# A change to a kernel

A Trainium2 kernel in Tile for eight cores. Each change is traced through the code before it is run; then its result is given, and at the end why.

## The inputs

From the reference program:

~~~python
D_MODEL = 1024
BATCH = 1
SEQ = 512
DEPTH = 1
HEAD_DIM = 64
MEM_LEN = 256
GRID_W = 64
NA_HEADS = D_MODEL // (2 * HEAD_DIM)
NA_WIN_ROWS = 8
NA_WIN_COLS = 16
DIL_PAIRS = ((128, 1), (512, 4), (2048, 16))
DIL_GROUPS = len(DIL_PAIRS)
DIL_HEADS_PER_GROUP = D_MODEL // (4 * HEAD_DIM)
DIL_HEADS = DIL_GROUPS * DIL_HEADS_PER_GROUP
DIL_BLOCK = 128
MEM_HEADS = 4
T5_BUCKETS = 32
T5_MAX_DIST = 1024
N_GROUPS = 4
EXPERTS_PER_GROUP = 8
N_EXPERTS = N_GROUPS * EXPERTS_PER_GROUP
TOP_K = 2
D_EXPERT = D_MODEL // 2
MOE_BLOCK = 256
EPS = 1e-6
NEG_INF = -1e30
NA_W = NA_HEADS * HEAD_DIM
DIL_W = DIL_HEADS * HEAD_DIM
DIL_OUT_W = DIL_HEADS_PER_GROUP * HEAD_DIM
MEM_W = MEM_HEADS * HEAD_DIM
IN_COLS = 3 * NA_W + 3 * DIL_W + MEM_W
MIX_W = NA_W + DIL_OUT_W + MEM_W
IN_SPLITS = (NA_W, 2 * NA_W, 3 * NA_W, 3 * NA_W + DIL_W, 3 * NA_W + 2 * DIL_W, 3 * NA_W + 3 * DIL_W)
kernel_name = 'hybrid_natten_dilated_memory_hmoe_encoder'
_drawn_inputs = setup_float32
def setup_float32(seed: int = 0) -> dict:
    key = jax.random.key(0)
    ks = jax.random.split(key, 18)
    f32 = jnp.float32
    def nrm(k, shape, sc):
        return jax.random.normal(k, shape, f32) * sc
    L = DEPTH
    return {
        'x': nrm(ks[0], (BATCH, SEQ, D_MODEL), 1.0),
        'mem': nrm(ks[1], (BATCH, MEM_LEN, D_MODEL), 1.0),
        'g_mix': 1.0 + nrm(ks[2], (L, D_MODEL), 0.02),
        'w_in': nrm(ks[3], (L, D_MODEL, IN_COLS), D_MODEL ** -0.5),
        'qk_gain': 1.0 + nrm(ks[4], (L, 3, 2, HEAD_DIM), 0.02),
        'na_rpb': nrm(ks[5], (L, NA_HEADS, 2 * NA_WIN_ROWS - 1, 2 * NA_WIN_COLS - 1), 0.1),
        't5_table': nrm(ks[6], (T5_BUCKETS, DIL_HEADS), 0.1),
        'g_mem': 1.0 + nrm(ks[7], (L, D_MODEL), 0.02),
        'w_mem_kv': nrm(ks[8], (L, D_MODEL, 2 * MEM_W), D_MODEL ** -0.5),
        'w_out': nrm(ks[9], (L, MIX_W, D_MODEL), MIX_W ** -0.5),
        'g_ffn': 1.0 + nrm(ks[10], (L, D_MODEL), 0.02),
        'w_r1': nrm(ks[11], (L, D_MODEL, N_GROUPS), D_MODEL ** -0.5),
        'b_r1': nrm(ks[12], (L, N_GROUPS), 0.01),
        'w_r2': nrm(ks[13], (L, D_MODEL, N_EXPERTS), D_MODEL ** -0.5),
        'b_r2': nrm(ks[14], (L, N_EXPERTS), 0.01),
        'w1': nrm(ks[15], (L, N_EXPERTS, D_MODEL, D_EXPERT), D_MODEL ** -0.5),
        'w3': nrm(ks[16], (L, N_EXPERTS, D_MODEL, D_EXPERT), D_MODEL ** -0.5),
        'w2': nrm(ks[17], (L, N_EXPERTS, D_EXPERT, D_MODEL), D_EXPERT ** -0.5),
    }
def setup_float32(seed=0):
    import zlib
    import numpy as np
    out = dict(_drawn_inputs(seed))
    spreads = {}
    factors = {'g_mix': 3.76,
     'qk_gain': 4.464,
     'na_rpb': 2.933,
     't5_table': 3.163,
     'g_mem': 8.0,
     'b_r1': 23.648,
     'b_r2': 31.448,
     'g_ffn': 8.0}
    for name, (base, spread) in spreads.items():
        noise = np.random.default_rng([zlib.crc32(name.encode()), seed]).standard_normal(out[name].shape)
        drawn = base * np.exp(spread * noise) if base else spread * noise
        out[name] = jnp.asarray(drawn.astype(out[name].dtype))
    for name, factor in factors.items():
        out[name] = (out[name] * factor).astype(out[name].dtype)
    return out
def setup_inputs():
    return {k: jnp.asarray(v).astype(jnp.bfloat16) for k, v in setup_float32(0).items()}
~~~

## The kernel

This version passes the check below. Parts that the changes do not touch are left out, as marked.

~~~python
import math
import ml_dtypes
import numpy as np
from concourse import bass, mybir
F32 = mybir.dt.float32
BF = mybir.dt.bfloat16
F16 = mybir.dt.float16
I32 = mybir.dt.int32
SYNC = mybir.DependencyInfo(mybir.DependencyClass.Sync, mybir.DependencyReason.DATA)
AF = mybir.ActivationFunctionType
OP = mybir.AluOpType
AX = mybir.AxisListType
AP = bass.AP
EPS = 1e-6
NEG = -1e30
GROUPS = [list(range(8))]
ALL = ("core_a", "core_b", "hbm")
def input_shard_spec():
    return {
        "w1": (None, ALL, None, None),
        "w3": (None, ALL, None, None),
        "w2": (None, ALL, None, None),
    }
def t5_bucket(rel):
    rel = np.asarray(rel)
    n = np.abs(rel)
    upper = (rel > 0).astype(np.int64) * 16
    nf = np.maximum(n, 1).astype(np.float32)
    large = 8 + (np.log(nf / np.float32(8)) / np.float32(math.log(1024 / 8)) * np.float32(8)).astype(np.int64)
    return upper + np.where(n < 8, n, np.minimum(large, 15))
def bias_onehots():
    oh = np.zeros((2, 33, 8, 256), np.float32)
    n = np.arange(-127, 128)
    for s in range(2):
        deltas = [-1, 0, 1] + ([1, 2, 3] if s == 0 else [-3, -2, -1])
        vecs = [(4 * n + dl, 64, 1) for dl in deltas] + [(4 * n, 256, 4), (4 * n, 1024, 16)]
        for v, (d, half, dil) in enumerate(vecs):
            ok = (np.abs(d) <= half) & (d % dil == 0)
            b = t5_bucket(d)
            idx = np.where(ok, b, 32)
            oh[s, idx, v, np.arange(255)] = 1.0
    return oh.reshape(2, 33, 2048)
def na_masks():
    i = np.arange(128)
    cc = 15 - i % 16
    m = np.zeros((128, 3, 2, 4, 8, 4), np.float32)
    j = np.arange(16)
    def window(c, kc):
        c0 = np.clip(c - 8, 0, 48)
        return np.where((kc[None, :] >= c0[:, None]) & (kc[None, :] < c0[:, None] + 16), 0.0, NEG)
# ... lines 51 to 54 left out
    return m.reshape(128, 768)
def consts():
    eye = np.eye(128, dtype=np.float32)
    tri = (np.arange(128)[:, None] <= np.arange(128)[None, :]).astype(np.float32)
    i = np.arange(128)
    permd, permn = np.zeros((128, 128), np.float32), np.zeros((128, 128), np.float32)
    permd[127 - ((i % 8) * 16 + (i // 8 - 2) % 16), i] = 1.0
    permn[(7 - i // 4 % 8) * 16 + 15 - (4 * (i // 32) + i % 4), i] = 1.0
    iota = np.broadcast_to(np.arange(1, 65, dtype=np.float32), (128, 64))
    return np.concatenate([eye, permd, permn, tri, np.ones((128, 128), np.float32), iota, na_masks()], axis=1)
def kernel(tc, ins, outs):
    nc = tc.nc
    V, S, T, G, Y = nc.vector, nc.scalar, nc.tensor, nc.gpsimd, nc.sync
    bf16 = ml_dtypes.bfloat16
    c16_d = nc.inline_tensor(consts().astype(bf16), name="c16")
    eye_d = nc.inline_tensor(np.eye(128, dtype=np.float32), name="eye32")
# ... lines 71 to 74 left out
    half_d = nc.inline_tensor(half, name="halves")
    ms_d = nc.dram_tensor("ms_scratch", [512], F32)
    tv_d = nc.dram_tensor("t5_scratch", [8 * 256], BF)
    rp_d = nc.dram_tensor("rpb_scratch", [512], BF)
    pid = Y.partition_id()
    s_y, j_y = pid % 2, pid // 2
    pid_g = G.partition_id()
    s_g, j_g = pid_g % 2, pid_g // 2
    pid_t = T.partition_id()
    s_t = pid_t % 2
    x_in, mem_in, w_in, wm_in = ins["x"][0], ins["mem"][0], ins["w_in"][0], ins["w_mem_kv"][0]
    import contextlib
    with contextlib.ExitStack() as es:
        P1 = es.enter_context(tc.sbuf_pool(name="persist", bufs=1))
        PS = es.enter_context(tc.psum_pool(name="psS", bufs=3))
        PT = es.enter_context(tc.psum_pool(name="psT", bufs=2))
        def ps_s(shape, dt=F32, name="sbank"):
            return PS.tile(shape, dt, name=name, tag="S")
        def ps_t(shape, dt=F32, name="tbank"):
            return PT.tile(shape, dt, name=name, tag="T")
        E1s = contextlib.ExitStack()
        E1 = E1s.enter_context(tc.sbuf_pool(name="early", bufs=1))
        W = E1s.enter_context(tc.sbuf_pool(name="work", bufs=2))
        R1s = contextlib.ExitStack()
        R1 = R1s.enter_context(tc.sbuf_pool(name="proj", bufs=1, side="right"))
        w1s = P1.tile([128, 4, 8, 512], BF, name="w1s")
        w3s = P1.tile([128, 4, 8, 512], BF, name="w3s")
        wo = P1.tile([128, 3, 4, 1024], BF, name="wo")
        wz = P1.tile([128, 512], BF, name="wz")
        V.memset(wz[:], 0.0)
        def warm(n, after=None):
            lhs = wz[:, 0:64]
            if after is not None:
                g = W.tile([128, 64], BF, name="gatew")
                rows = after.shape[0]
                G.memset(g[:], 0.0)
                G.tensor_copy(out=g[0:rows, 0:1], in_=after)
                lhs = g[:]
            wp = ps_t([64, 512])
            for _ in range(n):
                T.matmul(wp[:], lhsT=lhs, rhs=wz[:], start=True, stop=True)
        c16 = P1.tile([128, 1472], BF, name="c16")
        x = R1.tile([128, 4, 1024], BF, name="x")
        wd = R1.tile([128, 8, 10, 64], BF, name="wd")
        wn = R1.tile([128, 8, 3, 64], BF, name="wn")
        eye = P1.tile([128, 128], F32, name="eye")
        gx = P1.tile([128, 8], BF, name="gx")
        gm = P1.tile([128, 8], BF, name="gm")
        gf = P1.tile([128, 8], BF, name="gf")
        S.dma_start(out=c16[:, 0:128], in_=c16_d[:, 0:128])
        for c2 in range(2):
# ... lines 126 to 130 left out
            if c2 == 0:
                S.dma_start(out=gx[:], in_=ins["g_mix"][0].rearrange("(p k) -> p k", k=8))
        w_pk = w_in.rearrange("(p k) c -> p k c", k=8)
        for k in range(8):
            Y.dma_start(out=wd[:, k], in_=AP(w_pk.tensor, w_pk.offset + 1536 + 64 * j_y + 4096 * k, [[8 * 4096, 128], [256, 10], [1, 64]]))
        mm = R1.tile([128, 2, 1024], BF, name="mm")
        Y.dma_start(out=mm[:], in_=mem_in.rearrange("(b a) d -> a b d", a=128))
        wm = R1.tile([128, 8, 2, 64], BF, name="wm")
        for t in range(2):
            Y.dma_start(out=wm[:, :, t, :], in_=AP(wm_in.tensor, wm_in.offset + 64 * j_y + 256 * t, [[8 * 512, 128], [512, 8], [1, 64]]))
        for t in range(3):
            Y.dma_start(out=wn[:, :, t, :], in_=AP(w_pk.tensor, w_pk.offset + 64 * pid + 512 * t, [[8 * 4096, 128], [4096, 8], [1, 64]]))
        t5c = E1.tile([33, 3], BF, name="t5c")
        V.memset(t5c[:], NEG)
        rpz = E1.tile([1, 512], BF, name="rpz")
        V.memset(rpz[:], 0.0)
        toh = E1.tile([33, 2048], BF, name="toh")
        t5s = ins["t5_table"]
        G.dma_start(out=rpz[0:1, 8:473], in_=ins["na_rpb"][0][bass.ds(pid_g, 1)].rearrange("o r c -> o (r c)"))
        G.dma_start(out=toh[:], in_=oh_d[bass.ds(s_g, 1)].rearrange("o p c -> p (o c)"))
        G.dma_start(out=t5c[0:32, :], in_=AP(t5s.tensor if hasattr(t5s, "tensor") else t5s, j_g + 0, [[12, 32], [4, 3]]))
        G.dma_start(out=rp_d[:].unsqueeze(0), in_=rpz[:])
        G.dma_start(out=c16[:, 128:], in_=c16_d[:, 128:])
        idb, permd, permn, tri, ones, iota = (c16[:, o:o + n] for o, n in ((0, 128), (128, 128), (256, 128), (384, 128), (512, 128), (640, 64)))
        namask = c16[:, 704:1472].rearrange("p (v h x r c) -> p v h x r c", v=3, h=2, x=4, r=8)
        nraw = E1.tile([128, 256], BF, name="nraw")
        rpt = rp_d[:]
        G.dma_start(out=nraw[:, 0:249], in_=AP(rpt.tensor, rpt.offset, [[31, 8], [1, 16], [1, 249]]))
        hv = P1.tile([128, 2], F32, name="hv")
        G.dma_start(out=hv[:], in_=half_d[bass.ds(s_g, 1)].rearrange("o p c -> p (o c)"))
        t5v = E1.tile([1, 2048], BF, name="t5v")
        for c in range(4):
            t5p = ps_t([1, 512])
            if c < 3:
                T.matmul(t5p[:], lhsT=t5c[:, 0:1], rhs=toh[:, 512 * c:512 * c + 512], start=True, stop=True)
# ... lines 166 to 168 left out
            if c % 2:
                S.copy(out=t5v[:, 512 * c:512 * c + 512], in_=t5p[:])
            else:
                V.tensor_copy(out=t5v[:, 512 * c:512 * c + 512], in_=t5p[:])
        G.dma_start(out=tv_d[:].unsqueeze(0), in_=t5v[:])
        draw = E1.tile([128, 8, 128], BF, name="draw")
        tvt = tv_d[:]
        gains = P1.tile([128, 6], BF, name="gains")
        gsrc = ins["qk_gain"][0].rearrange("a b d -> d (a b)")
        for h in range(2):
            G.dma_start(out=gains[64 * h:64 * h + 64, :], in_=gsrc)
        G.dma_start(out=draw[:], in_=AP(tvt.tensor, tvt.offset, [[1, 128], [256, 8], [1, 128]]))
        G.dma_start(out=eye[:], in_=eye_d[:, :])
        G.dma_start(out=gm[:], in_=ins["g_mem"][0].rearrange("(p k) -> p k", k=8))
        G.dma_start(out=gf[:], in_=ins["g_ffn"][0].rearrange("(p k) -> p k", k=8))
        idh = P1.tile([128, 128], F16, name="idh")
        G.tensor_copy(out=idh[:], in_=idb)
        warm(12)
        gx32 = P1.tile([128, 8], F32, name="gx32")
        V.tensor_copy(out=gx32[:], in_=gx[:])
        gm32 = P1.tile([128, 8], F32, name="gm32")
        gf32 = P1.tile([128, 8], F32, name="gf32")
        xh = R1.tile([128, 8, 512], BF, name="xh")
        xl = R1.tile([128, 8, 512], BF, name="xl")
        xk = x[:].rearrange("a r (p k) -> a r k p", k=8)
        xts = [ps_s([128, 4, 512], BF) for _ in range(2)]
        for r2 in range(2):
            for k2 in range(2):
                for r in (2 * r2, 2 * r2 + 1):
                    for k in range(4):
                        T.transpose(xts[k2][:, k, 128 * r:128 * r + 128], xk[:, r, 4 * k2 + k, :], idb)
        for k2 in range(2):
            for k in range(4):
                kk = 4 * k2 + k
                xhv, xlv = (z[:, kk, :].rearrange("p (n c) -> p c n", c=4) for z in (xh, xl))
                xtv = xts[k2][:, k, :].rearrange("p (c n) -> p c n", c=4)
                S.activation(out=xhv, in_=xtv, func=AF.Copy, scale=gx32[:, kk:kk + 1])
                V.scalar_tensor_tensor(out=xlv, in0=xtv, scalar=gx32[:, kk:kk + 1], in1=xhv, op0=OP.mult, op1=OP.subtract)
        ms = E1.tile([128, 4], F32, name="ms")
        msa = E1.tile([128, 10], F32, name="msa")
        for r in range(4):
            junk = W.tile([128, 1024], BF, name="junk")
            S.activation(out=junk[:], in_=x[:, r, :], func=AF.Square, accum_out=ms[:, r:r + 1])
        G.dma_start(out=ms_d[:].rearrange("(p c) -> p c", c=4), in_=ms[:])
        G.dma_start(out=msa[:, 4:8], in_=ms_d[:].rearrange("(t p) -> p t", t=4))
        tmp4 = E1.tile([128, 4], F32, name="tmp4")
        V.tensor_scalar(out=tmp4[:, 0:2], in0=ms[:, 2:4], scalar1=hv[:, 1:2], scalar2=None, op0=OP.mult)
        V.tensor_scalar(out=tmp4[:, 2:4], in0=ms[:, 2:4], scalar1=hv[:, 0:1], scalar2=None, op0=OP.mult)
        V.scalar_tensor_tensor(out=msa[:, 0:2], in0=ms[:, 0:2], scalar=hv[:, 0:1], in1=tmp4[:, 0:2], op0=OP.mult, op1=OP.add)
        V.scalar_tensor_tensor(out=msa[:, 2:4], in0=ms[:, 0:2], scalar=hv[:, 1:2], in1=tmp4[:, 2:4], op0=OP.mult, op1=OP.add)
        offs = [2 * s_t, 2 * s_t + 1, 2 - 2 * s_t, 3 - 2 * s_t]
        def cls_lhs(xx, k, b):
            a = xx[:, k, :]
            return AP(a.tensor, a.offset + offs[b], [list(a.ap[0]), [4, 128]], dep_tracking_offset=a.offset)
        ua = ps_s([128, 2, 512])
        ub = ps_t([128, 4, 128])
        for k in range(8):
            for hl, xx in enumerate((xh, xl)):
                for b in range(2):
                    lhs = cls_lhs(xx, k, b)
# ... lines 229 to 232 left out
        V.tensor_copy(out=gm32[:], in_=gm[:])
        V.tensor_copy(out=gf32[:], in_=gf[:])
        mh = R1.tile([128, 8, 256], BF, name="mh")
        ml = R1.tile([128, 8, 256], BF, name="ml")
        mk = mm[:].rearrange("a r (p k) -> a r k p", k=8)
        mt = ps_s([128, 8, 256], BF)
        for r in range(2):
            for k in range(8):
                T.transpose(mt[:, k, 128 * r:128 * r + 128], mk[:, r, k, :], idb)
        for k in range(8):
            S.activation(out=mh[:, k, :], in_=mt[:, k, :], func=AF.Copy, scale=gm32[:, k:k + 1])
            V.scalar_tensor_tensor(out=ml[:, k, :], in0=mt[:, k, :], scalar=gm32[:, k:k + 1], in1=mh[:, k, :], op0=OP.mult, op1=OP.subtract)
        for r in range(2):
            junk = W.tile([128, 1024], BF, name="junk")
            S.activation(out=junk[:], in_=mm[:, r, :], func=AF.Square, accum_out=msa[:, 8 + r:9 + r])
        um = ps_t([128, 2, 128])
        for k in range(8):
            for hl, xx in enumerate((mh, ml)):
                for r in range(2):
                    T.matmul(um[:, r, :], lhsT=xx[:, k, 128 * r:128 * r + 128], rhs=wm[:, k].rearrange("p s c -> p (s c)"), start=(k == 0 and hl == 0 and r == 0), stop=(k == 7 and hl == 1), skip_group_check=True)
        un = ps_s([128, 2, 512])
        for t in (1, 2, 3, 0):
            for k in range(8):
                for hl, xx in enumerate((xh, xl)):
                    T.matmul(un[:, t // 2, 192 * (t % 2):192 * (t % 2) + 192], lhsT=xx[:, k, 128 * t:128 * t + 128], rhs=wn[:, k].rearrange("p s c -> p (s c)"), start=(k == 0 and hl == 0 and t in (1, 2)), stop=(k == 7 and hl == 1), skip_group_check=True)
        wo_in = ins["w_out"][0]
        chain = []
        def bulk(out, in_):
            d = Y.dma_start(out=out, in_=in_)
            if len(chain) >= 3:
                tc.add_manual_dep(d.ins, chain[-3].ins.name, SYNC, reason="few in flight")
            chain.append(d)
        for k2 in range(2):
# ... lines 266 to 275 left out
        w2s = R2.tile([128, 4, 4, 1024], BF, name="w2s")
        for e in range(4):
            for m2 in range(2):
                bulk(w2s[:, e, 2 * m2:2 * m2 + 2], ins["w2"][0][e].rearrange("(p m) d -> p m d", m=4)[:, 2 * m2:2 * m2 + 2])
        wr = P1.tile([128, 8, 36], BF, name="wr")
        G.dma_start(out=wr[:, :, 0:4], in_=ins["w_r1"][0].rearrange("(p k) n -> p k n", k=8))
        G.dma_start(out=wr[:, :, 4:36], in_=ins["w_r2"][0].rearrange("(p k) n -> p k n", k=8))
        rb = P1.tile([64, 36], BF, name="rb")
        G.dma_start(out=rb[:, 0:4], in_=ins["b_r1"][0:1, :].to_broadcast([64, 4]))
        G.dma_start(out=rb[:, 4:36], in_=ins["b_r2"][0:1, :].to_broadcast([64, 32]))
        xr = P1.tile([64, 1024], BF, name="xr")
        for c in range(4):
            G.dma_start(out=xr[16 * c:16 + 16 * c, :], in_=AP(x_in.tensor, x_in.offset + pid_g * 65536 + 1024 * c, [[4096, 16], [1, 1024]]))
        wr32 = P1.tile([128, 8, 36], F32, name="wr32")
        G.tensor_tensor(out=wr32[:], in0=wr[:], in1=gf[:].unsqueeze(2).to_broadcast([128, 8, 36]), op=OP.mult)
        gprod = P1.tile([128, 3], F32, name="gprod")
        V.tensor_tensor(out=gprod[:], in0=gains[:].rearrange("p (a b) -> p a b", b=2)[:, :, 0], in1=gains[:].rearrange("p (a b) -> p a b", b=2)[:, :, 1], op=OP.mult)
        V.tensor_scalar(out=gprod[:], in0=gprod[:], scalar1=0.125, scalar2=None, op0=OP.mult)
        gq2 = P1.tile([128, 1], F32, name="gq2")
        V.tensor_copy(out=gq2[0:64], in_=gprod[0:64, 2:3])
        V.tensor_copy(out=gq2[64:128], in_=gprod[64:128, 1:2])
        dbias = E1.tile([128, 8, 128], BF, name="dbias")
        dsrc = draw[:].rearrange("p v (r x) -> p v x r", x=16)
        ddst = dbias[:].rearrange("p v (x r) -> p v x r", r=8)
        G.tensor_copy(out=ddst[:, :, 2:16], in_=dsrc[:, :, 0:14])
        G.tensor_copy(out=ddst[:, :, 0:2], in_=dsrc[:, :, 14:16])
        nbias = E1.tile([128, 3, 2, 128], BF, name="nbias")
# ... lines 303 to 308 left out
        def rsqrt(out, in_, shape):
            n = shape[1]
            y = out
            t = W.tile([128, 18], F32, name="newt")[0:shape[0], 0:n]
            V.tensor_scalar(out=y.bitcast(I32), in0=in_.bitcast(I32), scalar1=1, scalar2=None, op0=OP.logical_shift_right)
            V.tensor_scalar(out=y.bitcast(I32), in0=y.bitcast(I32), scalar1=-1, scalar2=0x5F3759DF, op0=OP.mult, op1=OP.add)
            for _ in range(2):
                V.tensor_tensor(out=t, in0=y, in1=y, op=OP.mult)
                V.scalar_tensor_tensor(out=t, in0=t, scalar=-0.5, in1=in_, op0=OP.mult, op1=OP.mult)
                V.scalar_tensor_tensor(out=y, in0=t, scalar=1.5, in1=y, op0=OP.add, op1=OP.mult)
        ex = E1.tile([128, 10], F32, name="ex")
        rx = E1.tile([128, 10], F32, name="rx")
        V.tensor_scalar(out=ex[:], in0=msa[:], scalar1=1.0 / 1024, scalar2=EPS, op0=OP.mult, op1=OP.add)
        rsqrt(rx[:], ex[:], [128, 10])
        V.tensor_scalar(out=ex[:], in0=ex[:], scalar1=EPS, scalar2=None, op0=OP.mult)
        exb = E1.tile([128, 26], F32, name="exb")
        V.tensor_copy(out=exb[:, 0:14].rearrange("p (u t) -> p u t", u=2), in_=ex[:, 0:2].unsqueeze(2).to_broadcast([128, 2, 7]))
        V.tensor_copy(out=exb[:, 14:16], in_=ex[:, 2:4])
        V.tensor_copy(out=exb[:, 16:18], in_=ex[:, 8:10])
        V.tensor_copy(out=exb[:, 18:26].rearrange("p (t s) -> p t s", s=2), in_=ex[:, 4:8].unsqueeze(2).to_broadcast([128, 4, 2]))
        sq = E1.tile([128, 18, 64], F32, name="sq")
        S.activation(out=sq[:, 0:14, :].rearrange("p (u t) c -> p u t c", u=2)[:, :, 0:6].rearrange("p u t c -> p u (t c)"), in_=ua[:, :, 0:384], func=AF.Square)
        S.activation(out=sq[:, 0:14, :].rearrange("p (u t) c -> p u t c", u=2)[:, :, 6], in_=ub[:, 0:2, 64:128], func=AF.Square)
        S.activation(out=sq[:, 14:16, :], in_=ub[:, 2:4, 0:64], func=AF.Square)
        S.activation(out=sq[:, 16:18, :], in_=um[:, :, 0:64], func=AF.Square)
        st = E1.tile([128, 18], F32, name="st")
        rs = E1.tile([128, 18], F32, name="rs")
        V.tensor_reduce(out=st[:], in_=sq[:], axis=AX.X, op=OP.add)
        V.scalar_tensor_tensor(out=st[:], in0=st[:], scalar=1.0 / 64, in1=exb[:, 0:18], op0=OP.mult, op1=OP.add)
        rsqrt(rs[:], st[:], [128, 18])
        qn = E1.tile([128, 2, 8, 64], F32, name="qn")
# ... lines 340 to 343 left out
        V.tensor_tensor(out=qn[:, :, 5:8:2], in0=uav[:, :, :, 2, :], in1=rs7[:, :, 2:6:3].unsqueeze(3).to_broadcast([128, 2, 2, 64]), op=OP.mult)
        V.tensor_tensor(out=qn[:, :, 4], in0=ub[:, 0:2, 64:128], in1=rs7[:, :, 6:7].to_broadcast([128, 2, 64]), op=OP.mult)
        V.tensor_tensor(out=qn[:, :, 6], in0=um[:, :, 0:64], in1=rs[:, 16:18].unsqueeze(2).to_broadcast([128, 2, 64]), op=OP.mult)
        kn = E1.tile([128, 2, 64], F32, name="kn")
        V.tensor_tensor(out=kn[:], in0=ub[:, 2:4, 0:64], in1=rs[:, 14:16].unsqueeze(2).to_broadcast([128, 2, 64]), op=OP.mult)
        qT = E1.tile([128, 2, 2, 128], F32, name="qT")
        k01 = E1.tile([128, 4, 128], F32, name="k01")
        k2m = E1.tile([128, 2, 128], F32, name="k2m")
# ... lines 352 to 358 left out
        S.activation(out=qT[:, 0], in_=tp[:, :, 0, :], func=AF.Copy, scale=gprod[:, 1:2])
        V.tensor_copy(out=k01[:, 0:2, :], in_=tp[:, :, 1, :])
        V.tensor_copy(out=k01[0:64, 2:4, :], in_=tpo[:])
        S.activation(out=qT[:, 1], in_=tp[:, :, 2, :], func=AF.Copy, scale=gq2[:])
        S.copy(out=k2m[:], in_=tp[:, :, 3, :])
        vd = E1.tile([128, 2, 3, 64], F16, name="vd")
        vo = E1.tile([128, 2, 64], F16, name="vo")
        vm = E1.tile([128, 2, 64], F16, name="vm")
        V.tensor_tensor(out=vd[:, :, 0:2].rearrange("p u s c -> p u (s c)"), in0=ua[:, :, 384:512], in1=rx[:, 0:2].unsqueeze(2).to_broadcast([128, 2, 128]), op=OP.mult)
        for u in range(2):
            S.activation(out=vd[:, u, 2, :], in_=ub[:, u, 0:64], func=AF.Copy, scale=rx[:, u:u + 1])
            S.activation(out=vo[:, u, :], in_=ub[:, 2 + u, 64:128], func=AF.Copy, scale=rx[:, 2 + u:3 + u])
            S.activation(out=vm[:, u, :], in_=um[:, u, 64:128], func=AF.Copy, scale=rx[:, 8 + u:9 + u])
        snd = P1.tile([64, 8, 3, 64], F16, name="snd")
        den = E1.tile([128, 8], F32, name="den")
        mxs = E1.tile([128, 8], F32, name="mxs")
        ovs = ps_s([128, 8, 64], name="ovs")
        scd = []
        for u in range(2):
            sc = ps_s([128, 768])
            scd.append(sc)
            T.matmul(sc[:, 0:256], lhsT=permd, rhs=dbias[:, 1 - u:3 - u], start=True, stop=False, skip_group_check=True)
# ... lines 381 to 388 left out
        pd = E1.tile([128, 2, 768], F16, name="pd")
        pm = E1.tile([128, 2, 256], F16, name="pm")
# ... lines 391 to 393 left out
        V.tensor_reduce(out=mxs[:, 2:4], in_=scm[:], axis=AX.X, op=OP.max, negate=True)
        for u in range(2):
            S.activation(out=pm[:, u], in_=scm[:, u], func=AF.Exp, bias=mxs[:, 2 + u:3 + u], accum_out=den[:, 2 + u:3 + u])
        pdT = E1.tile([128, 2, 6, 128], F16, name="pdT")
        for u in range(2):
            pt = ps_t([128, 6, 128], F16)
            for i in range(6):
                T.transpose(pt[:, i, :], pd[:, u, 128 * i:128 * i + 128], idh[:])
            if u == 0:
                V.tensor_copy(out=pdT[:, u], in_=pt[:])
            else:
                S.copy(out=pdT[:, u], in_=pt[:])
            vals = [vd[:, 0, 0, :], vd[:, 1, 0, :], vo[:, 0, :], vo[:, 1, :], vd[:, u, 1, :], vd[:, u, 2, :]]
            for i in range(6):
                T.matmul(ovs[:, u, :], lhsT=pdT[:, u, i, :], rhs=vals[i], start=(u == 0 and i == 0), stop=(i == 5), skip_group_check=True)
        pmT = E1.tile([128, 4, 128], F16, name="pmT")
        pt = ps_t([128, 4, 128], F16)
        for i in range(4):
            T.transpose(pt[:, i, :], pm[:, i // 2, 128 * (i % 2):128 * (i % 2) + 128], idh[:])
        V.tensor_copy(out=pmT[:], in_=pt[:])
        for i in range(4):
            T.matmul(ovs[:, 2 + i // 2, :], lhsT=pmT[:, i, :], rhs=vm[:, i % 2, :], start=False, stop=(i % 2 == 1), skip_group_check=True)
        rden = E1.tile([128, 8], F32, name="rden")
        V.reciprocal(out=rden[:, 0:4], in_=den[:, 0:4])
        osb = E1.tile([128, 4, 64], F16, name="osb")
        V.tensor_tensor(out=osb[:], in0=ovs[:, 0:4], in1=rden[:, 0:4].unsqueeze(2).to_broadcast([128, 4, 64]), op=OP.mult)
# ... lines 420 to 432 left out
        sqn = W.tile([128, 1024], BF, name="junk")[:].bitcast(F32).rearrange("p (s c) -> p s c", c=64)
# ... lines 434 to 436 left out
        stn = E1.tile([128, 8], F32, name="stn")
        rn = E1.tile([128, 8], F32, name="rn")
        V.tensor_reduce(out=stn[:], in_=sqn, axis=AX.X, op=OP.add)
        V.scalar_tensor_tensor(out=stn[:], in0=stn[:], scalar=1.0 / 64, in1=exb[:, 18:26], op0=OP.mult, op1=OP.add)
        rsqrt(rn[:], stn[:], [128, 8])
        nq = E1.tile([128, 4, 2, 64], F32, name="nq")
        vn = E1.tile([128, 4, 64], F16, name="vn")
# ... lines 444 to 447 left out
        qnT = E1.tile([64, 5, 128], F32, name="qnT")
        knT = E1.tile([64, 5, 128], F32, name="knT")
# ... lines 450 to 453 left out
        S.activation(out=qnT[:, 0:4, :], in_=tqk[:, 0], func=AF.Copy, scale=gprod[0:64, 0:1])
        S.activation(out=qnT[:, 4, 0:64], in_=tqk[:, 0, 0, 0:64], func=AF.Copy, scale=gprod[0:64, 0:1])
        qflat = qnT[:].rearrange("p a b -> p (a b)")
        V.tensor_copy(out=knT[:, 0:4, :], in_=tqk[:, 1])
        V.tensor_copy(out=knT[:, 4, :], in_=tqk[:, 1, 0, :])
# ... lines 459 to 463 left out
        pn = E1.tile([128, 4, 256], F16, name="pn")
        pnT = E1.tile([128, 8, 128], F16, name="pnT")
        for h in range(2):
            V.tensor_reduce(out=mxs[:, 4 + 2 * h:6 + 2 * h], in_=scn[:, 2 * h:2 * h + 2], axis=AX.X, op=OP.max, negate=True)
            for t in (2 * h, 2 * h + 1):
                S.activation(out=pn[:, t], in_=scn[:, t], func=AF.Exp, bias=mxs[:, 4 + t:5 + t], accum_out=den[:, 4 + t:5 + t])
        for h in range(2):
            pt = ps_t([128, 4, 128], F16)
            for i in range(4):
                T.transpose(pt[:, i, :], pn[:, 2 * h + i // 2, 128 * (i % 2):128 * (i % 2) + 128], idh[:])
            V.tensor_copy(out=pnT[:, 4 * h:4 * h + 4], in_=pt[:])
            for t in (2 * h, 2 * h + 1):
                for i in range(2):
                    T.matmul(ovs[:, 4 + t, :], lhsT=pnT[:, 2 * t + i, :], rhs=vn[:, (t + i) % 4, :], start=False, stop=(i == 1), skip_group_check=True)
        V.reciprocal(out=rden[:, 4:8], in_=den[:, 4:8])
        onb = E1.tile([128, 4, 64], F16, name="onb")
        V.tensor_tensor(out=onb[:], in0=ovs[:, 4:8], in1=rden[:, 4:8].unsqueeze(2).to_broadcast([128, 4, 64]), op=OP.mult)
        ntp = ps_t([64, 4, 128], F16)
        for t in range(4):
            T.transpose(ntp[:, t, :], onb[:, t, :], idh[:])
        for t in range(4):
            dst = snd[:, :, 0, :].rearrange("p r (c x) -> p r x c", c=4)[:, :, 4 * t:4 * t + 4, :]
            src = ntp[:, t, :].rearrange("p (x r c) -> p r x c", r=8, x=4)
            if t % 2 == 0:
                V.tensor_copy(out=dst, in_=src)
            else:
                S.copy(out=dst, in_=src)
        E1s.close()
        L = es.enter_context(tc.sbuf_pool(name="late2", bufs=1, reuse_waits="tile"))
        W = es.enter_context(tc.sbuf_pool(name="work2", bufs=2, reuse_waits="tile"))
        rcv = L.tile([128, 4, 192], F16, name="rcv")
# ... lines 495 to 502 left out
        x2 = L.tile([64, 1024], F32, name="x2")
# ... lines 504 to 506 left out
        ss = L.tile([64, 1], F32, name="ss")
        r2 = L.tile([64, 1], F32, name="r2")
        jk = L.tile([64, 1024], BF, name="jk")
        S.activation(out=jk[:], in_=x2[:], func=AF.Square, accum_out=ss[:])
        V.tensor_scalar(out=ss[:], in0=ss[:], scalar1=1.0 / 1024, scalar2=EPS, op0=OP.mult, op1=OP.add)
        rsqrt(r2[:], ss[:], [64, 1])
        z = L.tile([64, 1024], BF, name="z")
        S.activation(out=z[:], in_=x2[:], func=AF.Copy, scale=r2[:])
        zt = L.tile([128, 4, 1024], BF, name="zt")
# ... lines 516 to 522 left out
        x2T = L.tile([128, 8, 64], F32, name="x2T")
        V.tensor_copy(out=x2T[:], in_=xtp[:])
# ... lines 525 to 527 left out
        Lg = L.tile([64, 36], F32, name="Lg")
        V.scalar_tensor_tensor(out=Lg[:], in0=lg[:], scalar=r2[:], in1=rb[:], op0=OP.mult, op1=OP.add)
        sm = L.tile([64, 8], F32, name="sm")
        e1 = L.tile([64, 4], F32, name="e1")
        V.tensor_reduce(out=sm[:, 0:1], in_=Lg[:, 0:4], axis=AX.X, op=OP.max, negate=True)
        S.activation(out=e1[:], in_=Lg[:, 0:4], func=AF.Exp, bias=sm[:, 0:1], accum_out=sm[:, 1:2])
        pen = L.tile([64, 4], F32, name="pen")
        V.tensor_scalar(out=pen[:], in0=Lg[:, 0:4], scalar1=sm[:, 0:1], scalar2=0.0, op0=OP.add, op1=OP.is_equal)
        V.tensor_scalar(out=pen[:], in0=pen[:], scalar1=1.0, scalar2=-NEG, op0=OP.subtract, op1=OP.mult)
        Lm = L.tile([64, 4, 8], F32, name="Lm")
        V.tensor_tensor(out=Lm[:], in0=Lg[:, 4:36].rearrange("t (g e) -> t g e", g=4), in1=pen[:].unsqueeze(2).to_broadcast([64, 4, 8]), op=OP.add)
        Lf = Lm[:].rearrange("t g e -> t (g e)")
        t8 = L.tile([64, 8], F32, name="t8")
        V.max(out=t8[:], in_=Lf)
        V.tensor_scalar(out=sm[:, 2:3], in0=t8[:, 0:1], scalar1=-1.0, scalar2=None, op0=OP.mult)
        e2 = L.tile([64, 32], F32, name="e2")
# ... lines 544 to 547 left out
        msk = L.tile([64, 32], F32, name="msk")
        V.tensor_scalar(out=msk[:], in0=Lf, scalar1=t8[:, 1:2], scalar2=None, op0=OP.is_ge)
        gate = L.tile([64, 8, 4], F32, name="gate")
        V.scalar_tensor_tensor(out=gate[:].rearrange("t s e -> t (s e)"), in0=e2[:], scalar=sm[:, 5:6], in1=msk[:], op0=OP.mult, op1=OP.mult)
        gt = L.tile([128, 4, 4], F32, name="gt")
# ... lines 553 to 555 left out
        mk = L.tile([128, 4, 4], BF, name="mk")
        V.tensor_scalar(out=mk[:], in0=gt[:], scalar1=0.0, scalar2=None, op0=OP.is_gt)
        ghl = L.tile([128, 4, 2, 4], BF, name="ghl")
# ... lines 559 to 565 left out
        pos = L.tile([128, 16], F32, name="pos")
        V.tensor_tensor(out=pos[:].rearrange("p (a e) -> p a e", a=4), in0=cum[:], in1=mk[:], op=OP.mult)
        part = L.tile([128, 4, 1024], BF, name="part")
        def experts(c):
            if c:
                V.tensor_scalar(out=pos[:], in0=pos[:], scalar1=64.0, scalar2=None, op0=OP.subtract)
            oneh = L.tile([128, 4, 256], BF, name="oneh")
            V.tensor_tensor(out=oneh[:].rearrange("p a (e s) -> p (a e) s", s=64), in0=pos[:].unsqueeze(2).to_broadcast([128, 16, 64]), in1=iota.unsqueeze(1).to_broadcast([128, 16, 64]), op=OP.is_equal)
            xg = L.tile([128, 8, 256], BF, name="xg")
# ... lines 575 to 583 left out
            sT = L.tile([128, 2, 4, 128], BF, name="sT")
# ... lines 585 to 593 left out
            gs = L.tile([128, 2], F32, name="gs")
            gsb = L.tile([128, 2, 8], F32, name="gsb")
# ... lines 596 to 601 left out
            ysb = L.tile([128, 2, 1024], BF, name="ysb")
            for pr in range(2):
                yp = ps_s([128, 1024])
                for h in range(2):
# ... lines 606 to 612 left out
                    sl = W.tile([128, 4, 64], F32, name="sl")
                    S.activation(out=sl[:], in_=hp[:, 0], func=AF.Silu)
                    act = W.tile([128, 4, 64], BF, name="act")
# ... lines 616 to 635 left out
        red = L.tile([64, 1024], BF, name="red")
# ... lines 637 to 640 left out
        fo = L.tile([64, 1024], BF, name="fo")
        V.tensor_tensor(out=fo[:], in0=x2[:], in1=red[:], op=OP.add)
        fin = L.tile([128, 4, 1024], BF, name="fin")
# ... lines 644 to 648 left out
~~~

## The check

Each version is built for the chip and then run in the instruction-level simulator with its race detector on. The run must end, and the outputs must be finite and agree with the reference within bounds. A version can fail by a data race, a semaphore race, a deadlock, NaN or inf, wrong values, a read of memory that it has not written, or a refusal by the build. The simulator fills memory that was never written with NaN and refuses most reads of bytes that still belong to an earlier tile. Tile gives a tile its slot at its first write; tiles of one tag take their slots in the order in which the code first writes them, while other ready work may be reordered; a deadlock over slots is found when the kernel is built.

## Change 1, to the kernel above

~~~diff
--- before.py
+++ after.py
@@ -113,6 +113,7 @@
             wp = ps_t([64, 512])
             for _ in range(n):
                 T.matmul(wp[:], lhsT=lhs, rhs=wz[:], start=True, stop=True)
+        warm(9)
         c16 = P1.tile([128, 1472], BF, name="c16")
         x = R1.tile([128, 4, 1024], BF, name="x")
         wd = R1.tile([128, 8, 10, 64], BF, name="wd")
@@ -133,6 +134,15 @@
         w_pk = w_in.rearrange("(p k) c -> p k c", k=8)
         for k in range(8):
             Y.dma_start(out=wd[:, k], in_=AP(w_pk.tensor, w_pk.offset + 1536 + 64 * j_y + 4096 * k, [[8 * 4096, 128], [256, 10], [1, 64]]))
+        hv = P1.tile([128, 2], F32, name="hv")
+        Y.dma_start(out=hv[:], in_=half_d[bass.ds(s_y, 1)].rearrange("o p c -> p (o c)"))
+        gains = P1.tile([128, 6], BF, name="gains")
+        gsrc = ins["qk_gain"][0].rearrange("a b d -> d (a b)")
+        Y.dma_start(out=gm[:], in_=ins["g_mem"][0].rearrange("(p k) -> p k", k=8))
+        for h in range(2):
+            Y.dma_start(out=gains[64 * h:64 * h + 64, :], in_=gsrc)
+        Y.dma_start(out=eye[:], in_=eye_d[:, :])
+        Y.dma_start(out=gf[:], in_=ins["g_ffn"][0].rearrange("(p k) -> p k", k=8))
         mm = R1.tile([128, 2, 1024], BF, name="mm")
         Y.dma_start(out=mm[:], in_=mem_in.rearrange("(b a) d -> a b d", a=128))
         wm = R1.tile([128, 8, 2, 64], BF, name="wm")
@@ -156,8 +166,40 @@
         nraw = E1.tile([128, 256], BF, name="nraw")
         rpt = rp_d[:]
         G.dma_start(out=nraw[:, 0:249], in_=AP(rpt.tensor, rpt.offset, [[31, 8], [1, 16], [1, 249]]))
-        hv = P1.tile([128, 2], F32, name="hv")
-        G.dma_start(out=hv[:], in_=half_d[bass.ds(s_g, 1)].rearrange("o p c -> p (o c)"))
+        idh = P1.tile([128, 128], F16, name="idh")
+        G.tensor_copy(out=idh[:], in_=idb)
+        gx32 = P1.tile([128, 8], F32, name="gx32")
+        G.tensor_copy(out=gx32[:], in_=gx[:])
+        gm32 = P1.tile([128, 8], F32, name="gm32")
+        gf32 = P1.tile([128, 8], F32, name="gf32")
+        G.tensor_copy(out=gm32[:], in_=gm[:])
+        G.tensor_copy(out=gf32[:], in_=gf[:])
+        xh = R1.tile([128, 8, 512], BF, name="xh")
+        xl = R1.tile([128, 8, 512], BF, name="xl")
+        xk = x[:].rearrange("a r (p k) -> a r k p", k=8)
+        ms = E1.tile([128, 4], F32, name="ms")
+        msa = E1.tile([128, 10], F32, name="msa")
+        def square_sum(r, eng, src, dst):
+            junk = W.tile([128, 1024], BF, name="junk")
+            if eng is S:
+                S.activation(out=junk[:], in_=src, func=AF.Square, accum_out=dst)
+            else:
+                V.scalar_tensor_tensor(out=junk[:], in0=src, scalar=1.0, in1=src, op0=OP.mult, op1=OP.mult, accum_out=dst)
+        square_sum(0, S, x[:, 0, :], ms[:, 0:1])
+        square_sum(1, V, x[:, 1, :], ms[:, 1:2])
+        xts = [ps_s([128, 4, 512], BF) for _ in range(2)]
+        for r2 in range(2):
+            for k2 in range(2):
+                for r in (2 * r2, 2 * r2 + 1):
+                    for k in range(4):
+                        T.transpose(xts[k2][:, k, 128 * r:128 * r + 128], xk[:, r, 4 * k2 + k, :], idb)
+        for k2 in range(2):
+            for k in range(4):
+                kk = 4 * k2 + k
+                xhv, xlv = (z[:, kk, :].rearrange("p (n c) -> p c n", c=4) for z in (xh, xl))
+                xtv = xts[k2][:, k, :].rearrange("p (c n) -> p c n", c=4)
+                S.activation(out=xhv, in_=xtv, func=AF.Copy, scale=gx32[:, kk:kk + 1])
+                V.scalar_tensor_tensor(out=xlv, in0=xtv, scalar=gx32[:, kk:kk + 1], in1=xhv, op0=OP.mult, op1=OP.subtract)
         t5v = E1.tile([1, 2048], BF, name="t5v")
         for c in range(4):
             t5p = ps_t([1, 512])
@@ -173,53 +215,32 @@
         G.dma_start(out=tv_d[:].unsqueeze(0), in_=t5v[:])
         draw = E1.tile([128, 8, 128], BF, name="draw")
         tvt = tv_d[:]
-        gains = P1.tile([128, 6], BF, name="gains")
-        gsrc = ins["qk_gain"][0].rearrange("a b d -> d (a b)")
-        for h in range(2):
-            G.dma_start(out=gains[64 * h:64 * h + 64, :], in_=gsrc)
         G.dma_start(out=draw[:], in_=AP(tvt.tensor, tvt.offset, [[1, 128], [256, 8], [1, 128]]))
-        G.dma_start(out=eye[:], in_=eye_d[:, :])
-        G.dma_start(out=gm[:], in_=ins["g_mem"][0].rearrange("(p k) -> p k", k=8))
-        G.dma_start(out=gf[:], in_=ins["g_ffn"][0].rearrange("(p k) -> p k", k=8))
-        idh = P1.tile([128, 128], F16, name="idh")
-        G.tensor_copy(out=idh[:], in_=idb)
-        warm(12)
-        gx32 = P1.tile([128, 8], F32, name="gx32")
-        V.tensor_copy(out=gx32[:], in_=gx[:])
-        gm32 = P1.tile([128, 8], F32, name="gm32")
-        gf32 = P1.tile([128, 8], F32, name="gf32")
-        xh = R1.tile([128, 8, 512], BF, name="xh")
-        xl = R1.tile([128, 8, 512], BF, name="xl")
-        xk = x[:].rearrange("a r (p k) -> a r k p", k=8)
-        xts = [ps_s([128, 4, 512], BF) for _ in range(2)]
-        for r2 in range(2):
-            for k2 in range(2):
-                for r in (2 * r2, 2 * r2 + 1):
-                    for k in range(4):
-                        T.transpose(xts[k2][:, k, 128 * r:128 * r + 128], xk[:, r, 4 * k2 + k, :], idb)
-        for k2 in range(2):
-            for k in range(4):
-                kk = 4 * k2 + k
-                xhv, xlv = (z[:, kk, :].rearrange("p (n c) -> p c n", c=4) for z in (xh, xl))
-                xtv = xts[k2][:, k, :].rearrange("p (c n) -> p c n", c=4)
-                S.activation(out=xhv, in_=xtv, func=AF.Copy, scale=gx32[:, kk:kk + 1])
-                V.scalar_tensor_tensor(out=xlv, in0=xtv, scalar=gx32[:, kk:kk + 1], in1=xhv, op0=OP.mult, op1=OP.subtract)
-        ms = E1.tile([128, 4], F32, name="ms")
-        msa = E1.tile([128, 10], F32, name="msa")
-        for r in range(4):
-            junk = W.tile([128, 1024], BF, name="junk")
-            S.activation(out=junk[:], in_=x[:, r, :], func=AF.Square, accum_out=ms[:, r:r + 1])
+        square_sum(2, S, x[:, 2, :], ms[:, 2:3])
+        square_sum(3, V, x[:, 3, :], ms[:, 3:4])
         G.dma_start(out=ms_d[:].rearrange("(p c) -> p c", c=4), in_=ms[:])
         G.dma_start(out=msa[:, 4:8], in_=ms_d[:].rearrange("(t p) -> p t", t=4))
         tmp4 = E1.tile([128, 4], F32, name="tmp4")
-        V.tensor_scalar(out=tmp4[:, 0:2], in0=ms[:, 2:4], scalar1=hv[:, 1:2], scalar2=None, op0=OP.mult)
-        V.tensor_scalar(out=tmp4[:, 2:4], in0=ms[:, 2:4], scalar1=hv[:, 0:1], scalar2=None, op0=OP.mult)
-        V.scalar_tensor_tensor(out=msa[:, 0:2], in0=ms[:, 0:2], scalar=hv[:, 0:1], in1=tmp4[:, 0:2], op0=OP.mult, op1=OP.add)
-        V.scalar_tensor_tensor(out=msa[:, 2:4], in0=ms[:, 0:2], scalar=hv[:, 1:2], in1=tmp4[:, 2:4], op0=OP.mult, op1=OP.add)
+        G.tensor_scalar(out=tmp4[:, 0:2], in0=ms[:, 2:4], scalar1=hv[:, 1:2], scalar2=None, op0=OP.mult)
+        G.tensor_scalar(out=tmp4[:, 2:4], in0=ms[:, 2:4], scalar1=hv[:, 0:1], scalar2=None, op0=OP.mult)
+        G.scalar_tensor_tensor(out=msa[:, 0:2], in0=ms[:, 0:2], scalar=hv[:, 0:1], in1=tmp4[:, 0:2], op0=OP.mult, op1=OP.add)
+        G.scalar_tensor_tensor(out=msa[:, 2:4], in0=ms[:, 0:2], scalar=hv[:, 1:2], in1=tmp4[:, 2:4], op0=OP.mult, op1=OP.add)
         offs = [2 * s_t, 2 * s_t + 1, 2 - 2 * s_t, 3 - 2 * s_t]
         def cls_lhs(xx, k, b):
             a = xx[:, k, :]
             return AP(a.tensor, a.offset + offs[b], [list(a.ap[0]), [4, 128]], dep_tracking_offset=a.offset)
+        mh = R1.tile([128, 8, 256], BF, name="mh")
+        ml = R1.tile([128, 8, 256], BF, name="ml")
+        mk = mm[:].rearrange("a r (p k) -> a r k p", k=8)
+        mt = ps_s([128, 8, 256], BF)
+        for r in range(2):
+            for k in range(8):
+                T.transpose(mt[:, k, 128 * r:128 * r + 128], mk[:, r, k, :], idb)
+        for k in (0, 4, 1, 5, 2, 6, 3, 7):
+            S.activation(out=mh[:, k, :], in_=mt[:, k, :], func=AF.Copy, scale=gm32[:, k:k + 1])
+            V.scalar_tensor_tensor(out=ml[:, k, :], in0=mt[:, k, :], scalar=gm32[:, k:k + 1], in1=mh[:, k, :], op0=OP.mult, op1=OP.subtract)
+        square_sum(0, S, mm[:, 0, :], msa[:, 8:9])
+        square_sum(1, V, mm[:, 1, :], msa[:, 9:10])
         ua = ps_s([128, 2, 512])
         ub = ps_t([128, 4, 128])
         for k in range(8):
@@ -230,21 +251,6 @@
                     T.matmul(ub[:, b, :], lhsT=lhs, rhs=wd[:, k, 8:10].rearrange("p s c -> p (s c)"), start=(k == 0 and hl == 0 and b == 0), stop=(k == 7 and hl == 1), skip_group_check=True)
                 for b in range(2, 4):
                     T.matmul(ub[:, b, :], lhsT=cls_lhs(xx, k, b), rhs=wd[:, k, 3:7:3], start=False, stop=(k == 7 and hl == 1), skip_group_check=True)
-        V.tensor_copy(out=gm32[:], in_=gm[:])
-        V.tensor_copy(out=gf32[:], in_=gf[:])
-        mh = R1.tile([128, 8, 256], BF, name="mh")
-        ml = R1.tile([128, 8, 256], BF, name="ml")
-        mk = mm[:].rearrange("a r (p k) -> a r k p", k=8)
-        mt = ps_s([128, 8, 256], BF)
-        for r in range(2):
-            for k in range(8):
-                T.transpose(mt[:, k, 128 * r:128 * r + 128], mk[:, r, k, :], idb)
-        for k in range(8):
-            S.activation(out=mh[:, k, :], in_=mt[:, k, :], func=AF.Copy, scale=gm32[:, k:k + 1])
-            V.scalar_tensor_tensor(out=ml[:, k, :], in0=mt[:, k, :], scalar=gm32[:, k:k + 1], in1=mh[:, k, :], op0=OP.mult, op1=OP.subtract)
-        for r in range(2):
-            junk = W.tile([128, 1024], BF, name="junk")
-            S.activation(out=junk[:], in_=mm[:, r, :], func=AF.Square, accum_out=msa[:, 8 + r:9 + r])
         um = ps_t([128, 2, 128])
         for k in range(8):
             for hl, xx in enumerate((mh, ml)):
@@ -255,6 +261,15 @@
             for k in range(8):
                 for hl, xx in enumerate((xh, xl)):
                     T.matmul(un[:, t // 2, 192 * (t % 2):192 * (t % 2) + 192], lhsT=xx[:, k, 128 * t:128 * t + 128], rhs=wn[:, k].rearrange("p s c -> p (s c)"), start=(k == 0 and hl == 0 and t in (1, 2)), stop=(k == 7 and hl == 1), skip_group_check=True)
+        wr = P1.tile([128, 8, 36], BF, name="wr")
+        Y.dma_start(out=wr[:, :, 0:4], in_=ins["w_r1"][0].rearrange("(p k) n -> p k n", k=8))
+        Y.dma_start(out=wr[:, :, 4:36], in_=ins["w_r2"][0].rearrange("(p k) n -> p k n", k=8))
+        rb = P1.tile([64, 36], BF, name="rb")
+        Y.dma_start(out=rb[:, 0:4], in_=ins["b_r1"][0:1, :].to_broadcast([64, 4]))
+        Y.dma_start(out=rb[:, 4:36], in_=ins["b_r2"][0:1, :].to_broadcast([64, 32]))
+        xr = P1.tile([64, 1024], BF, name="xr")
+        for c in range(4):
+            Y.dma_start(out=xr[16 * c:16 + 16 * c, :], in_=AP(x_in.tensor, x_in.offset + pid * 65536 + 1024 * c, [[4096, 16], [1, 1024]]))
         wo_in = ins["w_out"][0]
         chain = []
         def bulk(out, in_):
@@ -277,23 +292,14 @@
         for e in range(4):
             for m2 in range(2):
                 bulk(w2s[:, e, 2 * m2:2 * m2 + 2], ins["w2"][0][e].rearrange("(p m) d -> p m d", m=4)[:, 2 * m2:2 * m2 + 2])
-        wr = P1.tile([128, 8, 36], BF, name="wr")
-        G.dma_start(out=wr[:, :, 0:4], in_=ins["w_r1"][0].rearrange("(p k) n -> p k n", k=8))
-        G.dma_start(out=wr[:, :, 4:36], in_=ins["w_r2"][0].rearrange("(p k) n -> p k n", k=8))
-        rb = P1.tile([64, 36], BF, name="rb")
-        G.dma_start(out=rb[:, 0:4], in_=ins["b_r1"][0:1, :].to_broadcast([64, 4]))
-        G.dma_start(out=rb[:, 4:36], in_=ins["b_r2"][0:1, :].to_broadcast([64, 32]))
-        xr = P1.tile([64, 1024], BF, name="xr")
-        for c in range(4):
-            G.dma_start(out=xr[16 * c:16 + 16 * c, :], in_=AP(x_in.tensor, x_in.offset + pid_g * 65536 + 1024 * c, [[4096, 16], [1, 1024]]))
         wr32 = P1.tile([128, 8, 36], F32, name="wr32")
         G.tensor_tensor(out=wr32[:], in0=wr[:], in1=gf[:].unsqueeze(2).to_broadcast([128, 8, 36]), op=OP.mult)
         gprod = P1.tile([128, 3], F32, name="gprod")
-        V.tensor_tensor(out=gprod[:], in0=gains[:].rearrange("p (a b) -> p a b", b=2)[:, :, 0], in1=gains[:].rearrange("p (a b) -> p a b", b=2)[:, :, 1], op=OP.mult)
-        V.tensor_scalar(out=gprod[:], in0=gprod[:], scalar1=0.125, scalar2=None, op0=OP.mult)
+        G.tensor_tensor(out=gprod[:], in0=gains[:].rearrange("p (a b) -> p a b", b=2)[:, :, 0], in1=gains[:].rearrange("p (a b) -> p a b", b=2)[:, :, 1], op=OP.mult)
+        G.tensor_scalar(out=gprod[:], in0=gprod[:], scalar1=0.125, scalar2=None, op0=OP.mult)
         gq2 = P1.tile([128, 1], F32, name="gq2")
-        V.tensor_copy(out=gq2[0:64], in_=gprod[0:64, 2:3])
-        V.tensor_copy(out=gq2[64:128], in_=gprod[64:128, 1:2])
+        G.tensor_copy(out=gq2[0:64], in_=gprod[0:64, 2:3])
+        G.tensor_copy(out=gq2[64:128], in_=gprod[64:128, 1:2])
         dbias = E1.tile([128, 8, 128], BF, name="dbias")
         dsrc = draw[:].rearrange("p v (r x) -> p v x r", x=16)
         ddst = dbias[:].rearrange("p v (x r) -> p v x r", r=8)
@@ -372,7 +378,7 @@
         snd = P1.tile([64, 8, 3, 64], F16, name="snd")
         den = E1.tile([128, 8], F32, name="den")
         mxs = E1.tile([128, 8], F32, name="mxs")
-        ovs = ps_s([128, 8, 64], name="ovs")
+        ovs = ps_t([128, 8, 64], name="ovs")
         scd = []
         for u in range(2):
             sc = ps_s([128, 768])
@@ -396,7 +402,7 @@
             S.activation(out=pm[:, u], in_=scm[:, u], func=AF.Exp, bias=mxs[:, 2 + u:3 + u], accum_out=den[:, 2 + u:3 + u])
         pdT = E1.tile([128, 2, 6, 128], F16, name="pdT")
         for u in range(2):
-            pt = ps_t([128, 6, 128], F16)
+            pt = ps_s([128, 6, 128], F16)
             for i in range(6):
                 T.transpose(pt[:, i, :], pd[:, u, 128 * i:128 * i + 128], idh[:])
             if u == 0:
@@ -468,10 +474,13 @@
             for t in (2 * h, 2 * h + 1):
                 S.activation(out=pn[:, t], in_=scn[:, t], func=AF.Exp, bias=mxs[:, 4 + t:5 + t], accum_out=den[:, 4 + t:5 + t])
         for h in range(2):
-            pt = ps_t([128, 4, 128], F16)
+            pt = ps_s([128, 4, 128], F16)
             for i in range(4):
                 T.transpose(pt[:, i, :], pn[:, 2 * h + i // 2, 128 * (i % 2):128 * (i % 2) + 128], idh[:])
-            V.tensor_copy(out=pnT[:, 4 * h:4 * h + 4], in_=pt[:])
+            if h:
+                S.copy(out=pnT[:, 4:8], in_=pt[:])
+            else:
+                V.tensor_copy(out=pnT[:, 0:4], in_=pt[:])
             for t in (2 * h, 2 * h + 1):
                 for i in range(2):
                     T.matmul(ovs[:, 4 + t, :], lhsT=pnT[:, 2 * t + i, :], rhs=vn[:, (t + i) % 4, :], start=False, stop=(i == 1), skip_group_check=True)
@@ -481,13 +490,10 @@
         ntp = ps_t([64, 4, 128], F16)
         for t in range(4):
             T.transpose(ntp[:, t, :], onb[:, t, :], idh[:])
-        for t in range(4):
-            dst = snd[:, :, 0, :].rearrange("p r (c x) -> p r x c", c=4)[:, :, 4 * t:4 * t + 4, :]
-            src = ntp[:, t, :].rearrange("p (x r c) -> p r x c", r=8, x=4)
-            if t % 2 == 0:
-                V.tensor_copy(out=dst, in_=src)
-            else:
-                S.copy(out=dst, in_=src)
+        ndst = snd[:, :, 0, :].rearrange("p r (c x) -> p r c x", c=4)
+        nsrc = ntp[:].rearrange("p t (x r c) -> p r c (t x)", r=8, x=4)
+        V.tensor_copy(out=ndst[:, :, 0:2], in_=nsrc[:, :, 0:2])
+        S.copy(out=ndst[:, :, 2:4], in_=nsrc[:, :, 2:4])
         E1s.close()
         L = es.enter_context(tc.sbuf_pool(name="late2", bufs=1, reuse_waits="tile"))
         W = es.enter_context(tc.sbuf_pool(name="work2", bufs=2, reuse_waits="tile"))
~~~

### Trace

1. The diff, hunk by hunk.
 - `warm(9)` is added right after `warm` is defined: one T-tag PSUM tile, reading `wz`.
 - Loads of `hv`, `gains`, `gm`, `eye`, `gf` move from the G queue to Y; `hv` now uses `s_y`.
 - `idh`, `gx32`, `gm32`, `gf32` become G copies placed before the `t5v` loop. `xts` and the `xh`/`xl` splits also move ahead of it, and `square_sum` appears, half on S and half on V. `warm(12)` is removed.
 - `tmp4` and `msa[:, 0:4]` move to G. `mt`, `mh`, `ml` and the `mm` squares move before `ua`, with the k order changed.
 - `wr`, `rb`, `xr` loads move to Y before `bulk`, with `pid` for `pid_g`. `gprod` and `gq2` move to G.
 - `ovs` goes from tag S to tag T. `pt` for `pd` and for `pn` goes from T to S. One `pnT` copy moves to S.
 - The copies `ntp` → `snd` become two copies split on c.

2. `warm(9)`: the writer of `wz` is `V.memset(wz[:], 0.0)`, above the definition. `ps_t`, `PT` and `W` exist by then. The tile [64, 512] F32 is 2048 B, one bank. `after` is None, so `gatew` is not used. It is written and never read, as before; its slot frees after the matmuls.

3. New Y loads: do the tiles exist at that line? `eye`, `gm`, `gf` are created just after `wn`, above. `hv` and `gains` are created beside their loads. `s_y` comes from `s_y, j_y = pid % 2, pid // 2`, the same value as `s_g` on the same core. These are plain loads without cast (`eye_d` is float32 into F32, `gains` BF from a bf16 input), so the DMA page's cast rule, which ties casts to the GpSimd queue, is not touched. `gains` has a stepped last dim: 64×6 elements, 384 two-byte descriptors per half over 16 engines, far under the 65,535 limit. Slow, not illegal by anything printed.

4. G copies: `G.tensor_copy(out=idh[:], in_=idb)` needs `idb`, defined on the line before `namask`, and the bytes `c16[:, 0:128]` come from the S load. `gx32` needs `gx`, loaded on S at c2 == 0. `gm32` and `gf32` wait for Y loads. Could G block on Y while Y blocks on G? The Y loads before that point (`x`, `wd`, `hv`, `gm`, `gains`, `eye`, `gf`, `mm`, `wm`, `wn`) write fresh tiles in P1 and R1 and have nothing on G to wait for. No cycle. All operands are SBUF, so the rule that GpSimd cannot reach PSUM holds.

5. `square_sum`: rows 0, 2 on S and 1, 3 on V. Every column of `ms` is written: `ms[:, 0:1]`, `1:2`, `2:3`, `3:4`, all before `G.dma_start(out=ms_d...)`. `msa` gets 0:4 on G, 4:8 by DMA, 8:9 on S and 9:10 on V, so `ex` reads no unwritten byte. The junk tile keeps tag and shape [128, 1024] BF with two buffers.
 Does the V form give the same number? `op0=OP.mult` with 1.0, then `op1=OP.mult` with the same source, gives x² per element. The accumulator must then add. The Trainium skill describes a per-partition accumulator for fused ops but does not say which reduction this builder attaches to `accum_out` here. If it used op1, the product would be wrong; a sum is the ordinary reading. This stays as a small residual. The accumulator is F32, so a low-precision objection has nothing to hold on to.
 The two V inputs are the same AP, so they start in the same quadrant and the vector hang condition does not arise.

6. `tmp4`/`msa` on G: same formulas with `hv` columns as [128, 1] F32 scalars, all SBUF. Each stage reads the partitions that the same core wrote, and Tile adds the semaphores. `gprod`/`gq2` on G: inputs from `gains`, outputs F32; `gq2[64:128]` reads `gprod[64:128, 1:2]` at the same partitions. A form with scalar and tensor on GpSimd is the least documented operand choice; no printed line rules it out.

7. PSUM budget: S has 3 slots of up to 4096 B (2 banks), 6 banks. T has 2 slots of one bank. `ovs` [128, 8, 64] F32 is 8·64·4 = 2048 B, exactly one bank, so T does not grow. `pt` [128, 6, 128] F16 is 1536 B and fits an S slot. Eight banks in all.

8. S slots, early. First writes in order: `xts0` (slot 0), `xts1` (1), `mt` (2), `ua`, `un`. `ua` waits for `xts0`'s readers, the S and V splits at kk 0 to 3; these need `gx32` and nothing from `ua`. `un` takes the next one, after `xts1` or `mt` is read. `mt`'s readers need `gm32`, from step 4. T slots: `wp`, four `t5p`, then `ub` and `um`. The `t5p` readers are S and V copies that come after the splits, and neither waits for a later T tile. No cycle.

9. S slots, middle. `un` stays live until the neighbourhood norm, so two slots remain. `ua` ends at `vd`. `sc` u=0 and u=1 take two. Then `pt` u=0 on S needs the slot of `scd[0]`, freed by the exponentials that produce `pd` (partly left out). Those do not depend on `pt`. `pt` u=1 takes the next freed slot. Later `tqk`, `scn` and the `pn` `pt`s follow with `ovs` no longer holding an S slot; `scn` plus rotating `pt`s needs two of three.

10. T slots with `ovs` pinned. `ovs` is first written by the u=0 matmul with `start=(u == 0 and i == 0)`, not at `ps_t(...)`. From there one T slot remains until `onb`. Printed users in between: the `pmT` `pt`, read by `V.tensor_copy(out=pmT[:], in_=pt[:])`, then released. `ntp` comes after `onb`. Can `pt` wait for `ovs` to free? Only if the other T slot is held by a tile waiting for `ovs`. `ub` and `um` end at `vd`/`vo`/`vm`, whose results the `ovs` matmuls need anyway. Lines 381 to 388 and 420 to 432, which may hold T tiles, are left out; a single transient T tile there fits.

11. Accumulation in `ovs`: the first matmul has 128 output partitions and `start=True`, so the bits of the whole bank over four quadrants are cleared. All later ones use `start=False` on disjoint columns and overwrite at first touch. No other live tile shares the T bank, so no foreign `start` clears these bits.

12. `mt` split order (0, 4, 1, 5, ...): k takes 512 B, so k 0 to 3 is bank 0 and 4 to 7 is bank 1. Each k still occurs once. V reads `mh[:, k]` after S writes it.

13. `ndst`/`nsrc`: the old destination column is c·16 + 4t + x, source t·128 + x·32 + r·4 + c. In the new form `(t x)` has t step 128 = 4·32 and x step 32, so it merges to 16 steps of 32, index 4t + x. The destination x step is 1, c step 16. Halves c 0:2 and 2:4 cover all 4. Identical map. V and S both read `ntp`'s bank; Tile serializes two engines on one bank of a tensor.
 `pnT`: h=0 writes `[:, 0:4]`, h=1 writes `[:, 4:8]`, as `4 * h` did.

14. `wr`, `rb`, `xr` on Y: `pid * 65536 + 1024 * c` equals the `pid_g` form. The loads come before `bulk`, so they do not queue behind waits for R1 space. `wr32` on G reads `wr` and `gf`, both written by Y. Total P1 bytes are unchanged.

15. Weighing: the riskiest new access is `ovs` in a T slot beside rotating T tiles; it closes with `V.tensor_copy(out=pmT[:], in_=pt[:])`, which frees the other slot without needing `ovs`. Residuals are the accumulator form on V, the fused form on GpSimd and hidden T tiles. No printed line gives a failure, so the forecast is a pass.

Verdict before the run: it passes the check (chance of passing: 82 in 100).

### Result

The version was refused by the build.

~~~text
ValueError: I-275: Engine Pool is invalid for TensorScalarPtr instruction. Must be DVE. A scalar_tensor_tensor runs only on the Vector engine (DVE), and the compiler refuses the program. Use nc.vector.scalar_tensor_tensor
~~~

## Trying a fix

The message refuses a `scalar_tensor_tensor` on engine Pool, which is `G`; it names the instruction TensorScalarPtr and requires DVE, which is `V`. Two printed calls have that form: `G.scalar_tensor_tensor(out=msa[:, 0:2], ...)` and `G.scalar_tensor_tensor(out=msa[:, 2:4], ...)`. The change moved both from `V` with the two `tmp4` products. Step 6 took the form as allowed and step 15 kept it as a residual. The fault is one of engine choice, so neither shapes nor order matter. The repair can issue both calls on `V` again. The `tmp4` lines are `tensor_scalar` calls, traced earlier and not named by the message, so they stay on `G`. The other printed `scalar_tensor_tensor` calls, those in `square_sum` and the splits included, already use `V`; the calls moved for `gprod` and `gq2` have other forms.

~~~diff
--- before.py
+++ after.py
@@ -224,6 +224,6 @@
         G.tensor_scalar(out=tmp4[:, 0:2], in0=ms[:, 2:4], scalar1=hv[:, 1:2], scalar2=None, op0=OP.mult)
         G.tensor_scalar(out=tmp4[:, 2:4], in0=ms[:, 2:4], scalar1=hv[:, 0:1], scalar2=None, op0=OP.mult)
-        G.scalar_tensor_tensor(out=msa[:, 0:2], in0=ms[:, 0:2], scalar=hv[:, 0:1], in1=tmp4[:, 0:2], op0=OP.mult, op1=OP.add)
-        G.scalar_tensor_tensor(out=msa[:, 2:4], in0=ms[:, 0:2], scalar=hv[:, 1:2], in1=tmp4[:, 2:4], op0=OP.mult, op1=OP.add)
+        V.scalar_tensor_tensor(out=msa[:, 0:2], in0=ms[:, 0:2], scalar=hv[:, 0:1], in1=tmp4[:, 0:2], op0=OP.mult, op1=OP.add)
+        V.scalar_tensor_tensor(out=msa[:, 2:4], in0=ms[:, 0:2], scalar=hv[:, 1:2], in1=tmp4[:, 2:4], op0=OP.mult, op1=OP.add)
         offs = [2 * s_t, 2 * s_t + 1, 2 - 2 * s_t, 3 - 2 * s_t]
         def cls_lhs(xx, k, b):
~~~

Both refused calls become the ones that the passing kernel used, so no printed `scalar_tensor_tensor` remains on Pool. `V` now waits for the two `tmp4` products on `G`, which need only `ms` and `hv`, so no cycle arises. The refusal may have hidden a later fault: the `gprod` calls on `G`, or a slot deadlock with `ovs` in one of two T slots, where left-out lines count. The slot count of the trace still closes, so a pass is likely. Chance of passing: 83 in 100.

The patched version passed the check.

The run confirms that the `G.tensor_scalar` calls build and that no second fault hid behind the refusal; it was not run on a chip. The patch cures the fault for the check. It gives up the move of two sums to `G`, so `V` waits there for `tmp4`. The forecast's "Both refused calls" says too much: the message reports one refusal and does not say which call it met.

## Why change 1 failed

The deciding rule is in the message itself: a `scalar_tensor_tensor` runs only on the Vector engine, whatever memory its operands lie in. Either of the two moved lines alone breaks it. In the kernel before the change both stood with `V.`, and that prefix was what protected them.

On a chip. The build refuses this version, so no program exists and nothing reaches a chip.

The trace in hindsight. Step 6 went wrong. It looked at the right lines, said "A form with scalar and tensor on GpSimd is the least documented operand choice; no printed line rules it out", and closed on the absence of a rule. It tested the operands' memory (all SBUF) and the formulas, but assumed that an operation offered under `G` is legal on that engine. Step 15 then ranked the `ovs` slot as the riskiest access and left the fused form as a residual.

A hint was printed: in the kernel before the change, every visible `scalar_tensor_tensor` is a `V.` call, while the compute calls visible on `G` are `memset`, `tensor_copy` and `tensor_tensor`. That pattern proves nothing alone, since `G.tensor_scalar` was absent there too and builds in the patched version.

Step 5's doubt about `accum_out` on V is answered for the simulator: the patched version keeps `square_sum` and agrees with the reference within bounds. Step 10's slot count, which rested partly on left-out lines, also held in that build.

To carry over. When a change moves a compute call from one engine to another, check that the instruction itself is allowed on the new engine, apart from its operands' memory: here `scalar_tensor_tensor` is Vector-only, while this kernel's own `tensor_scalar` and `tensor_tensor` calls on `G` build.
